# A change to a kernel

A Trainium2 kernel in Tile. Each change is traced through the code before it is run; then its result is given, and at the end why.

## The inputs

From the reference program:

~~~python
D_MODEL = 1024
BATCH = 1
SEQ = 256
DEPTH = 2
GRID_W = 64
CTX_LEN = 256
EPS = 1e-6
MLSTM_HEADS = 8
MLSTM_DQK = 64
MLSTM_DV = 64
MLSTM_CONV = 3
MLSTM_CHUNK = 64
DIFF_HEADS = 4
DIFF_DQK = 64
DIFF_DV = 128
ROPE_BASE = 10000.0
Q_BLOCK = 128
CONV_WIDTH = 31
D_FF = 2816
N_EXPERTS = 8
TOP_K = 2
D_FF_EXPERT = 2816
MOE_BLOCK = 128
MQK = MLSTM_HEADS * MLSTM_DQK
MV = MLSTM_HEADS * MLSTM_DV
MG = 4 * MLSTM_HEADS
DQK = DIFF_HEADS * 2 * DIFF_DQK
DVW = DIFF_HEADS * DIFF_DV
OFF_MQ = 0
OFF_MK = OFF_MQ + MQK
OFF_MV = OFF_MK + MQK
OFF_MO = OFF_MV + MV
OFF_MG = OFF_MO + MV
OFF_DQ = OFF_MG + MG
OFF_DK = OFF_DQ + DQK
OFF_DV = OFF_DK + DQK
IN0_WIDTH = OFF_DV + DVW
MIX0_WIDTH = MV + DVW
F32 = jnp.float32
CHUNK = 64
N_MIXERS = 2
MIX_WIDTH = D_MODEL // 2
SGU_CHUNK = 128
SGU_HEADS = 4
SGU_HEAD_DIM = MIX_WIDTH // SGU_HEADS
CONV_WIDTH_2 = 3
N_MEM = 256
XA_HEADS = 4
XA_HEAD_DIM = MIX_WIDTH // XA_HEADS
N_EXPERTS_2 = 16
N_GROUPS = 4
GROUP_SIZE = N_EXPERTS_2 // N_GROUPS
def setup_inputs(seed=0):
    out = dict(first_inputs(seed))
    for name, value in second_inputs(seed + 1).items():
        if name != "x":
            out[name + "_2"] = value
    return out
def setup_inputs(seed=0):
    import zlib
    import numpy as np
    out = dict(_drawn_inputs(seed))
    spreads = {}
    factors = {'sgu_ln_g_2': 5.386, 'sgu_ln_b_2': 15.381, 'sgu_b_2': 8.0}
    for name, (base, spread) in spreads.items():
        noise = np.random.default_rng([zlib.crc32(name.encode()), seed]).standard_normal(out[name].shape)
        drawn = base * np.exp(spread * noise) if base else spread * noise
        out[name] = jnp.asarray(drawn.astype(out[name].dtype))
    for name, factor in factors.items():
        out[name] = (out[name] * factor).astype(out[name].dtype)
    return out
~~~

## The kernel

This version passes the check below. Parts that the changes do not touch are left out, as marked.

~~~python
import math
from collections import deque
from contextlib import ExitStack, contextmanager
import numpy as np
import concourse.bass as bass
import concourse.tile as tile
from concourse import mybir
from concourse._compat import with_exitstack
F32 = mybir.dt.float32
F32R = mybir.dt.float32r
I32 = mybir.dt.int32
BF16 = mybir.dt.bfloat16
AF = mybir.ActivationFunctionType
OP = mybir.AluOpType
AX = mybir.AxisListType
PSUM = bass.MemoryType.PSUM
D = 1024
S = 256
KC = D // 128
FF = 2816
NE1 = 8
# ... lines 22 to 29 left out
FILL = (4, 5, 99, 0)
# ... lines 31 to 44 left out
COL, NCOL = layout([("c", 8), ("c_ctx", 8), ("pre0", 8), ("fpre0", 8), ("pre1", 8),
# ... lines 46 to 49 left out
ROW, NROW = layout([("mpost0", D), ("fpost0", D), ("mpost1", D), ("fpost1", D), ("mng", 512),
# ... lines 51 to 113 left out
    o, _ = COL["gateb"]
# ... lines 115 to 129 left out
class Net:
    def __init__(self, tc, t, out, part=None):
        self.tc, self.nc, self.t, self.out = tc, tc.nc, t, out
        self.part = part or ("l0", "l1", "b0", "b1")
# ... lines 134 to 140 left out
    def bank(self, name="pb", tag="b"):
        return self.psp.tile([128, 512], F32, tag=tag, name=name, bufs=self.banks[tag])
# ... lines 143 to 148 left out
    def row_to(self, name, b):
        o, n = ROW[name]
        for c in range(0, n, 512):
            w = min(512, n - c)
            r = self.rowp.tile([1, 512], F32, tag="row", name="row_" + name)
            self.nc.gpsimd.dma_start(r[:, :w], self.t["rowv"][0:1, o + c:o + c + w])
            self.nc.gpsimd.partition_broadcast(b[:, c:c + w], r[:, :w])
    def row(self, name, pool, tag):
        b = pool.tile([128, ROW[name][1]], F32, tag=tag, name="bc_" + name)
        self.row_to(name, b)
        return b
    def mm3(self, out, l, r, start, stop):
        mm = self.nc.tensor.matmul
        mm(out, l[0], r[0], start=start, stop=False, skip_group_check=True)
        mm(out, l[0], r[1], start=False, stop=False, skip_group_check=True)
        mm(out, l[1], r[0], start=False, stop=stop, skip_group_check=True)
    def raw(self, src, a, b):
        if self.primed:
            return self.primed.popleft()
        p = self.ring.popleft()
        self.ring.append(p)
        x = p.tile([128, a, b], F32, tag="raw", name="raw")
        self.nc.sync.dma_start(x, src)
        return x
# ... lines 173 to 200 left out
        return p.tile(shape, dt, tag="raw", name=name), p
    def wsplit(self, x):
        nc = self.nc
        _, a, b = x.shape
        s = 1024 // b
        r = []
        for k in range(0, a, s):
            p = self.wring.popleft()
            self.wring.append(p)
            w = p.tile([128, 2, s, b], F32R, tag="raw", name="wh")
            hi, lo = w[:, 0], w[:, 1]
            nc.scalar.activation(hi, x[:, k:k + s, :], AF.Copy)
            nc.vector.tensor_tensor(lo, x[:, k:k + s, :], hi.bitcast(F32), OP.subtract)
            r += [(hi[:, i, :], lo[:, i, :]) for i in range(s)]
        return r
    def table(self, func):
        return self.nc.scalar.activation(self.tbl, self.ones[:, 0:1], func)
# ... lines 218 to 220 left out
    def room(self):
        return self.wkp.tile([128, 512], F32, tag="room", name="room", bufs=2)
# ... lines 223 to 225 left out
    def after(self, *ins):
        with ExitStack() as es:
            for i in ins:
                es.enter_context(self.tc.issue_after(i.ins))
            yield
# ... lines 231 to 234 left out
            def tile(dt, q):
                return self.smp.tile([128, n], dt, tag=f"rs{n}{q}", name="rs" + q)
# ... lines 237 to 240 left out
        for _ in range(3):
# ... lines 242 to 265 left out
    def transpose4(self, srcs, name="tp", tag="b"):
        p = self.bank(name, tag)
        for i, s in enumerate(srcs):
            self.nc.tensor.transpose(p[:, i * 128:(i + 1) * 128], s, self.ident)
        return p
    def to_T(self, x, hi, lo, cols=slice(0, 256), scale=None, shift=None, k0=0, keep=None):
        nc = self.nc
        nk = x.shape[2] // 128
        for k2 in range(0, nk, 2):
            p = self.transpose4([x[:, tt, (k2 + i) * 128:(k2 + i + 1) * 128] for i in range(2) for tt in range(2)])
            if scale is None:
                pv = p.rearrange("p (k t) -> p k t", k=2)
                h = hi[:, k0 + k2:k0 + k2 + 2, cols]
                nc.scalar.activation(h, pv, AF.Copy)
                nc.vector.tensor_tensor(lo[:, k0 + k2:k0 + k2 + 2, cols], pv, h.bitcast(F32), OP.subtract)
                if keep is not None:
                    nc.vector.tensor_copy(keep[:, k0 + k2:k0 + k2 + 2, cols], pv)
            else:
                for i in range(2):
                    k = k2 + i
                    pv = p[:, i * 256:(i + 1) * 256]
                    v = self.room()[:, :256]
                    nc.scalar.activation(hi[:, k0 + k, cols], pv, AF.Identity, scale=scale[:, k:k + 1],
                                         bias=shift[:, k:k + 1])
                    nc.vector.tensor_scalar(v, pv, scale[:, k:k + 1], shift[:, k:k + 1], op0=OP.mult, op1=OP.add)
                    nc.vector.tensor_tensor(lo[:, k0 + k, cols], v, hi[:, k0 + k, cols].bitcast(F32), OP.subtract)
# ... lines 292 to 298 left out
    def steps_T(self, w, c0, xT, ntok, evac, n=512, tag="g"):
        per = 512 // ntok
        nb = n // 128
        ps = [self.bank("gT", tag) for _ in range(-(-nb // per))]
# ... lines 303 to 312 left out
    def steps_N(self, w, c0, xT, toks, evac, n=512):
        per = 512 // n
        toks = list(toks)
        ps = [self.bank("gN", "g") for _ in range(-(-len(toks) // per))]
        out = [ps[i // per][:, (i % per) * n:(i % per + 1) * n] for i in range(len(toks))]
        for k, wt in enumerate(self.wstream(w, c0, n)):
# ... lines 319 to 326 left out
        for _ in self.steps_T(*a, **kw):
            pass
        self.tick(tick)
    def gemm_N(self, *a, tick=0, **kw):
        for _ in self.steps_N(*a, **kw):
            pass
        self.tick(tick)
    def setup(self):
# ... lines 335 to 341 left out
        self.X = cp.tile([128, 2, D], F32, name="X")
        self.ones = cp.tile([128, 128], F32, name="ones")
# ... lines 344 to 355 left out
        for layer, g, dst, then in todo:
# ... lines 357 to 378 left out
    def tick(self, n):
        for _ in range(n):
            next(self.mods, None)
    def row_bcast(self, mrow, j, dst=None):
        r = self.rowp.tile([1, 512], F32, tag="row", name="mod_row")
# ... lines 384 to 388 left out
    def gate_rows(self, mrow, j0, post, dst):
        self.row_to(post, dst)
        for j in range(2):
            sl = slice(j * 512, (j + 1) * 512)
# ... lines 393 to 398 left out
    def norm_T(self, x, hi, lo, cols, sc, pool, tag="raw", bufs=1, fill=0):
        nc = self.nc
        r = self.rms_rstd(self.halved(x), D, EPS)
        self.fill(fill)
        xn = pool.tile([128, 2, D], F32, tag=tag, name="xn", bufs=bufs)
        for tt in range(2):
            nc.vector.tensor_scalar(xn[:, tt, :], x[:, tt, :], r[:, tt:tt + 1], None, op0=OP.mult)
        self.to_T(xn, hi, lo, cols, sc[0], sc[1])
    def resid(self, y, gp, yg):
        nc = self.nc
        def gated():
            for tt in range(2):
                for j in range(2):
                    nc.vector.tensor_tensor(yg[tt][j], y[tt][j], gp[:, j * 512:(j + 1) * 512], OP.mult)
        r = self.rms_rstd(y, D, EPS, gated)
        for tt in range(2):
            for j in range(2):
                x = self.X[:, tt, j * 512:(j + 1) * 512]
                last = nc.vector.scalar_tensor_tensor(x, yg[tt][j], r[:, tt:tt + 1], x, op0=OP.mult, op1=OP.add)
# ... lines 418 to 443 stand in the diff
        w = self.t["w_kv_2"][layer]
        m = self.kvs[layer].tile([128, 2, 1024], F32, tag="raw", name=f"mem{layer}")
        kT = m[:, 0, :].rearrange("p (h m) -> p h m", h=4)
        v = m[:, 1, :].rearrange("p (m d) -> p m d", m=2)
        self.kv[layer] = kT, v
        def ek(i, p):
            nc.scalar.activation(kT[:, i, :], p, AF.Copy)
        def ev(i, p):
            nc.scalar.activation(v[:, i, :], p, AF.Copy)
        yield from self.steps_T(w, 0, memT, 256, ek, 512)
        yield from self.steps_N(w, 512, memT, range(2), ev, 512)
    def fillers(self):
        mem = self.raw(self.t["mem_2"][0].rearrange("(t p) d -> p t d", p=128), 2, D)
        memT, self.memp = zip(*[self.take([128, KC, 256], F32R, "memT") for _ in range(2)])
        self.to_T(mem, memT[0], memT[1])
# ... lines 459 to 461 left out
    def fill(self, n):
        for _ in range(n):
            next(self.filler, None)
    def layer0(self):
        nc, t, tc = self.nc, self.t, self.tc
        X = self.X
        w_in = t["l0_w_in"]
        with ExitStack() as es:
            def open_pool(name):
                return es.enter_context(tc.tile_pool(name=name, bufs=1))
            lu, lp = open_pool("l0u"), open_pool("l0")
# ... lines 473 to 475 left out
            ctx = lp.tile([128, 2, D], F32, tag="E", name="ctxn", bufs=2)
# ... lines 477 to 481 left out
            gp = lp.tile([128, D], F32, name="gp0")
# ... lines 483 to 487 left out
            uT = [lu.tile([128, KC, 512], F32R, tag="uT" + n, name="uT" + n) for n in "hl"]
# ... lines 489 to 494 left out
            gtp = gts.enter_context(tc.tile_pool(name="l0g", bufs=1))
# ... lines 496 to 519 left out
            G = [gtp.tile([64, 512], F32, name=f"gate{i}") for i in range(6)]
# ... lines 521 to 597 left out
            hn = lp.tile([128, 2, 512], F32, name="hn")
            mks = (self.cst("maskf"), self.cst("maskb"))
            for h in range(8):
# ... lines 601 to 616 left out
                E = lp.tile([128, 2, 896], F32, tag="E", name="E", bufs=2)
# ... lines 618 to 636 left out
                pv = Mb
                for d in range(2):
# ... lines 639 to 642 left out
                    for tt in range(2):
                        nc.tensor.matmul(o[:, tt * 128:(tt + 1) * 128], vA[:, tt, h, :],
                                         E[:, d, 512 + tt * 128:640 + tt * 128], start=False, stop=False,
                                         skip_group_check=True)
                    nc.tensor.matmul(o[:, (1 - d) * 128:(2 - d) * 128], vA[:, d, h, :], E[:, d, 768:896],
                                     start=False, stop=True, skip_group_check=True)
                hT = lp.tile([65, 512], F32, tag="hT", name="mhT", bufs=1)
# ... lines 650 to 671 left out
            def rope(i, p, dst):
                w = p.shape[-1]
                nc.scalar.activation(dst[:, i, :w], p, AF.Copy)
                pp = self.bank("rope", "g")
                nc.tensor.matmul(pp[:, :256], perm, dst[:, i, 0:256], start=True, stop=True)
                tmp = lp.tile([128, 256], F32, tag="rope", name="ropet", bufs=2)
                nc.vector.tensor_tensor(tmp, pp[:, :256], sin, OP.mult)
                nc.vector.tensor_tensor(dst[:, i, 0:256], dst[:, i, 0:256], cos, OP.mult)
                nc.vector.tensor_tensor(dst[:, i, 0:256], dst[:, i, 0:256], tmp, OP.add)
            for q in range(2):
                self.gemm_T(w_in, 2592 + q * 256, uT, 512, lambda i, p: rope(2 * q + i, p, dk), 256, tick=2)
            self.gemm_T(w_in, 2080, uT, 256, lambda i, p: rope(i, p, dq), tick=3)
# ... lines 684 to 699 stand in the diff
                    mxs = lp.tile([128, 2], F32, tag="mxs", name="mxs", bufs=3)
                    for s in range(2):
                        sp = self.bank("sc", "g")
                        hs = slice(s * 64, (s + 1) * 64)
                        nc.tensor.matmul(sp, dq[hs, h, qt * 128:(qt + 1) * 128], dk[hs, h, :], start=True, stop=True)
                        nc.vector.tensor_reduce(mxs[:, s:s + 1], sp, AX.X, OP.max)
                        nc.vector.tensor_scalar(mxs[:, s:s + 1], mxs[:, s:s + 1], -0.125, None, op0=OP.mult)
                        nc.scalar.activation(e[:, s, :], sp, AF.Exp, bias=mxs[:, s:s + 1], scale=0.125,
                                             accum_out=rs[:, s:s + 1])
                    nc.vector.reciprocal(rs[:, 2:4], rs[:, 0:2])
# ... lines 710 to 712 left out
                    pt = self.transpose4([e[:, 0, i * 128:(i + 1) * 128] for i in range(4)], "pT")
                    pT = e[:, 2, :].rearrange("p (a b) -> p a b", a=4)
                    nc.scalar.activation(pT, pt.rearrange("p (a b) -> p a b", a=4), AF.Copy)
                    for kt in range(4):
                        nc.tensor.matmul(po[:, h * 128:(h + 1) * 128], pT[:, kt, :], dv[:, kt, h * 128:(h + 1) * 128],
                                         start=(kt == 0), stop=(kt == 3))
                r = self.head_rstd(po, 4, lp)
                pov = po.rearrange("p (h d) -> p h d", h=4)
# ... lines 721 to 740 stand in the diff
        nc = self.nc
        w = 512 // nh
        sq = self.room()
        nc.scalar.activation(sq, x, AF.Square)
        s = self.smp.tile([128, nh], F32, tag=f"hs{nh}", name="hs")
        nc.vector.tensor_reduce(s, sq.rearrange("p (h d) -> p h d", h=nh), AX.X, OP.add)
        v = self.smp.tile([128, nh], F32, tag=f"hv{nh}", name="hv")
        nc.vector.tensor_scalar(v, s, 1.0 / w, EPS, op0=OP.mult, op1=OP.add)
        return self.rsqrt(v)
    def ffn0(self, gpf, m1rows):
        nc, t, tc = self.nc, self.t, self.tc
        with tc.tile_pool(name="f0", bufs=1) as fp:
            self.mark("ffn")
            self.mods1(m1rows, fp, (1, 2))
            uT, uTp = zip(*[self.take([128, KC, 256], F32R, "fuT" + n) for n in "hl"])
            xnp = self.ring.popleft()
            self.norm_T(self.X, uT[0], uT[1], slice(0, 256), self.scale_cols(0, "fpre0", 0, 3, 4, "a_f0"), xnp)
            yp = [[self.bank(f"y{i}{j}", "g") for j in range(2)] for i in range(2)]
            w2v = t["l0_ffn_w2"].rearrange("(k p) n -> p k n", p=128)
            f0 = 0
            while f0 < FF:
                n = 256
                nb = n // 128
                hT = [fp.tile([128, 2, 256], F32R, tag="hT" + c, name="hT" + c, bufs=2) for c in "hl"]
                sl = fp.tile([128, 2, 256], F32, tag="sl", name="sl", bufs=2)
                def gate(i, p):
                    nc.scalar.activation(sl[:, i, :], p, AF.Silu)
# ... lines 768 to 772 left out
                for k2 in range(0, nb, 2):
                    kk = f0 // 128 + k2
                    w2 = self.wsplit(self.raw(w2v[:, kk:kk + 2, :], 2, D))
                    for k in range(2):
                        hi, lo = w2[k]
                        for tt in range(2):
                            ts = slice(tt * 128, (tt + 1) * 128)
                            for j in range(2):
                                js = slice(j * 512, (j + 1) * 512)
# ... lines 782 to 798 left out
    def conv1(self, mrow):
        nc, t, tc = self.nc, self.t, self.tc
        with tc.tile_pool(name="l1", bufs=1) as lp:
# ... lines 802 to 806 left out
            uT, uTp = zip(*[self.take([128, KC, 256], F32R, "cuT" + n) for n in "hl"])
            self.norm_T(self.X, uT[0], uT[1], slice(0, 256), self.scale_cols(1, "pre1", 0, 0, 1, "a_1"), lp, "sq", fill=8)
            hp = lp.tile([128, KC, 288], F32, tag="sq", name="hpad")
# ... lines 810 to 831 left out
            def conv_pe(i):
                wd = lp.tile([128, 32, 32], F32, tag="wd", name="wd", bufs=2)
# ... lines 834 to 841 left out
                    x = lp.tile([128, 284], F32, tag="shs", name="shs", bufs=6)
# ... lines 843 to 853 left out
            def behind(nv, np_):
                more = False
                for q, n in (("v", nv), ("p", np_)):
                    for _ in range(n):
                        while back[q] and next(back[q][0], 1):
# ... lines 859 to 861 left out
            for q in range(4):
                for c0, ev in ((0, ev_a), (1024, ev_g)):
                    for _ in self.steps_T(t["l1_conv_pw1_w"], c0 + q * 256, uT, 256, lambda i, p: ev(q * 2 + i, p), 256):
                        behind(BEHIND[0], BEHIND[1])
                if q == 1:
                    gp = lp.tile([128, D], F32, name="gp1")
                    self.gate_rows(mrow[1], 0, "mpost1", gp)
                    gpf = self.cp2.tile([128, D], F32, tag="gpf", name="gpf1")
                    self.gate_rows(mrow[2], 2, "fpost1", gpf)
                    fsc, fsh = self.moe_rows(mrow, lp)
# ... lines 872 to 879 stand in the diff
            self.fill(FILL[0])
            mu = lp.tile([128, 284], F32, tag="shs", name="mu", bufs=6)[:, 0:256]
            nc.scalar.mul(mu, pm[:, :256], 1.0 / D)
            sq = lp.tile([128, KC, 256], F32, tag="sq", name="sq")
            pq = self.bank("lnv")
            for k in range(KC):
                nc.vector.tensor_tensor(cv[:, k, :], cv[:, k, :], mu, OP.subtract)
                nc.scalar.activation(sq[:, k, :], cv[:, k, :], AF.Square)
                nc.tensor.matmul(pq[:, :256], self.ones, sq[:, k, :], start=(k == 0), stop=(k == KC - 1))
            self.fill(FILL[1])
            vr = lp.tile([128, 284], F32, tag="shs", name="vr", bufs=6)[:, 0:256]
            nc.vector.tensor_scalar(vr, pq[:, :256], 1.0 / D, EPS, op0=OP.mult, op1=OP.add)
            rs = self.rsqrt(vr, lambda dt, q: lp.tile([128, 284], dt, tag="shs", name="rs" + q, bufs=6)[:, 0:256])
            hT = [self.take([128, KC, 256], F32R, "chT" + n, p)[0] for n, p in zip("hl", uTp)]
            for k in range(KC):
                nc.vector.tensor_tensor(cv[:, k, :], cv[:, k, :], rs, OP.mult)
                nc.scalar.activation(sq[:, k, :], cv[:, k, :], AF.Silu, scale=self.colv("clg", k), bias=self.colv("clb", k))
                self.split(hT[0][:, k, :], hT[1][:, k, :], sq[:, k, :])
# ... lines 898 to 912 stand in the diff
            self.ring.extend(uTp)
            parts = [(tt, slice(j * 512, (j + 1) * 512)) for tt in range(2) for j in range(2)]
            def scaled():
# ... lines 916 to 924 stand in the diff
        g = sp.tile([128, D], F32, name="fsc")
        self.row_to("fpre1r", g)
        sh = sp.tile([128, D], F32, name="fsh")
        for j in range(2):
            sl = slice(j * 512, (j + 1) * 512)
# ... lines 930 to 952 stand in the diff
        return self.nc.scalar.activation(uh[0][:, tt, :], u[:, tt, :], AF.Copy)
    def low(self, uh, u, tt, j):
        js = slice(j * 512, (j + 1) * 512)
        return self.nc.vector.tensor_tensor(uh[1][:, tt, js], u[:, tt, js], uh[0][:, tt, js].bitcast(F32), OP.subtract)
    def rank(self, x, tie, pool, nm):
        nc = self.nc
        _, g, n = x.shape
        d = pool.tile([128, g, n, n], F32, name=nm + "d")
        rk = pool.tile([128, g, n], F32, name=nm + "rk")
        tv = tie.rearrange("p (a b) -> p a b", a=n)[:, None, :, :].to_broadcast([128, g, n, n])
        nc.vector.tensor_tensor(d, x[:, :, None, :].to_broadcast([128, g, n, n]),
                                x[:, :, :, None].to_broadcast([128, g, n, n]), OP.subtract)
        nc.vector.tensor_tensor(d, d, tv, OP.is_gt)
        nc.vector.tensor_reduce(rk, d, AX.X, OP.add)
        return rk
    def slot_counts(self, mask, E, slot):
        nc = self.nc
        p = self.bank("pos")
        bf, ones = self.zo[:, 0, :], self.zo[:, 1, :]
        nc.tensor.matmul(p[:, 0:E], bf, mask[:, 0, :], start=True, stop=True)
        nc.tensor.matmul(p[:, E:2 * E], ones, mask[:, 0, :], start=True, stop=False)
        nc.tensor.matmul(p[:, E:2 * E], bf, mask[:, 1, :], start=False, stop=True)
        nc.tensor.matmul(p[:, 2 * E:3 * E], ones, mask[:, 0, :], start=True, stop=False)
        nc.tensor.matmul(p[:, 2 * E:3 * E], ones, mask[:, 1, :], start=False, stop=True)
        nc.vector.scalar_tensor_tensor(slot, p[:, :2 * E].rearrange("p (t e) -> p t e", t=2), 1.0, mask, op0=OP.add, op1=OP.mult)
        return p[:, 2 * E:3 * E]
    def onehot1(self, mp, io, sl):
        oh = mp.tile([128, 2, 128], F32R, tag="oh", name="oh", bufs=2)
        self.nc.vector.tensor_tensor(oh, io[:, None, :].to_broadcast([128, 2, 128]),
                                     sl[:, :, None].to_broadcast([128, 2, 128]), OP.is_equal)
        return oh
    def moe(self, E, F, uh, oh0, G, slot, ci, w1, w3, w2, acc, mp):
        nc, tc = self.nc, self.tc
        iota = self.cst("iota")
        def onehot(io, sl):
            return self.onehot1(mp, io, sl)
        def gather(oh):
            xg = [mp.tile([128, KC, 128], F32R, tag="xg" + c, name="xg" + c, bufs=2) for c in "hl"]
            for k0 in range(0, KC, 4):
                xs, p = self.room(), self.bank("xs")
                for q in range(4):
                    nc.tensor.matmul(p, oh[:, q % 2, :], uh[q // 2][:, q % 2, k0 * 128:(k0 + 4) * 128],
                                     start=(q == 0), stop=(q == 3))
                (nc.scalar.copy if k0 else nc.vector.tensor_copy)(xs, p)
                pt = self.transpose4([xs[:, i * 128:(i + 1) * 128] for i in range(4)], "xg").rearrange("p (k t) -> p k t", k=4)
                h = xg[0][:, k0:k0 + 4, :]
                nc.scalar.activation(h, pt, AF.Copy)
                nc.vector.tensor_tensor(xg[1][:, k0:k0 + 4, :], pt, h.bitcast(F32), OP.subtract)
            return xg
        blocks = [(f, min(512, F - f)) for f in range(0, F, 512)]
        class Job:
            def __init__(j, w1e, w3e, w2e, oh, gcol, first):
                j.w1, j.w3, j.w2 = w1e, w3e, w2e.rearrange("(k p) n -> p k n", p=128)
                j.oh, j.gcol, j.first = oh, gcol, first
                j.xg = gather(oh)
                j.oht = transposed(oh.bitcast(F32))
                j.y = None
                j.h = {}
            def up(j, i, w):
                f0, n = blocks[i]
                p = self.bank("up")
                for k, wt in enumerate(self.wstream((j.w1, j.w3)[w], f0, n)):
                    self.mm3(p[:, :n], (j.xg[0][:, k, :], j.xg[1][:, k, :]), wt, k == 0, k == KC - 1)
                if w == 0:
                    j.h[i] = mp.tile([128, 512], F32, tag="h", name="h", bufs=2)
                    nc.scalar.activation(j.h[i][:, :n], p[:, :n], AF.Silu)
                else:
                    nc.vector.tensor_tensor(j.h[i][:, :n], p[:, :n], j.h[i][:, :n], OP.mult)
            def down(j, i):
# ... lines 1022 to 1025 left out
                pt = self.transpose4([h[:, q * 128:(q + 1) * 128] for q in range(n // 128)], "hT")
                hT = [mp.tile([128, 512], F32R, tag="hT" + c, name="hT" + c, bufs=2) for c in "hl"]
                nc.scalar.activation(hT[0][:, :n], pt[:, :n], AF.Copy)
                nc.vector.tensor_tensor(hT[1][:, :n], pt[:, :n], hT[0][:, :n].bitcast(F32), OP.subtract)
                for k2 in range(0, n // 128, 2):
                    kk = f0 // 128 + k2
                    w2 = self.wsplit(self.raw(j.w2[:, kk:kk + 2, :], 2, D))
                    for k in range(2):
                        hi, lo = w2[k]
                        ks = slice((k2 + k) * 128, (k2 + k + 1) * 128)
                        for q in range(2):
                            js = slice(q * 512, (q + 1) * 512)
                            self.mm3(j.y[q], (hT[0][:, ks], hT[1][:, ks]), (hi[:, js], lo[:, js]),
                                     kk + k == 0, kk + k == F // 128 - 1)
            def combine(j):
                for q in range(2):
                    y = [mp.tile([128, 512], F32R, tag="y" + c, name="y" + c, bufs=2) for c in "hl"]
                    self.split(y[0], y[1], j.y[q])
                    for tt in range(2):
                        js = slice(q * 512, (q + 1) * 512)
# ... lines 1046 to 1086 left out
        with self.aside(), tc.If(cnt > self.CAP):
            with tc.For_i(0, E, 1) as ei:
                nc.vector.tensor_scalar(ecur, ecur, 1.0, None, op0=OP.add)
                sel = mp.tile([128, E], F32, name="osel")
                nc.vector.tensor_scalar(sel, self.cst("eid")[:, :E], ecur, None, op0=OP.is_equal)
                pc = mp.tile([128, 2, 2], F32, name="opc")
                junk = mp.tile([128, E], F32, name="ojunk")
                for tt in range(2):
                    for i, src in enumerate((slot, G)):
# ... lines 1096 to 1098 left out
                for i in range(nb):
                    j.up(i, 0)
                    j.up(i, 1)
                    j.down(i)
                j.combine()
    def moe_layer1(self, gpf):
        nc, t, tc = self.nc, self.t, self.tc
# ... lines 1106 to 1127 stand in the diff
                nc.vector.scalar_tensor_tensor(s1[:, i], rk, float(i), lg, op0=OP.is_equal, op1=OP.mult)
            nc.vector.tensor_reduce(l1, s1, AX.X, OP.add)
# ... lines 1130 to 1151 stand in the diff
    def ln_rows(self, gname, bname, gb):
        self.row_to(gname, gb[:, 0, :])
        self.row_to(bname, gb[:, 1, :])
    def ln_stats(self, st, z, tt, j):
        self.nc.vector.bn_stats(st[:, tt, j, :], z[:, tt, j * 512:(j + 1) * 512])
    def ln_room(self):
        return self.smp.tile([128, 2, 2, 6], F32, tag="bst", name="bst")
    def layer_norm(self, st, z, gb, dst, tts=(0, 1)):
        nc = self.nc
        nt, nb = len(tts), z.shape[2] // 512
        mv = self.smp.tile([128, nt, 2], F32, tag=f"bmv{nt}", name="bmv")
        for i, tt in enumerate(tts):
            nc.vector.bn_aggr(mv[:, i, :], st[:, tt, 0:nb, :])
        v = self.smp.tile([128, nt], F32, tag=f"lnv{nt}", name="lnvv")
        nc.vector.tensor_scalar(v, mv[:, :, 1], LN_EPS, None, op0=OP.add)
        r = self.rsqrt(v)
        parts = [(i, tt, slice(j * 512, (j + 1) * 512)) for i, tt in enumerate(tts) for j in range(nb)]
        for i, tt, js in parts:
            nc.vector.scalar_tensor_tensor(z[:, tt, js], z[:, tt, js], mv[:, i, 0:1], gb[:, 0, js],
                                           op0=OP.subtract, op1=OP.mult)
        for i, tt, js in parts:
            nc.vector.scalar_tensor_tensor(dst[:, tt, js], z[:, tt, js], r[:, i:i + 1], gb[:, 1, js],
                                           op0=OP.mult, op1=OP.add)
    def cross(self, qT, kv, mixT, lp):
# ... lines 1176 to 1178 left out
        for h in range(4):
            ps = self.bank("xs")
# ... lines 1181 to 1194 left out
            pt = self.transpose4([p[:, tt, m * 128:(m + 1) * 128] for m in range(2) for tt in range(2)], "xpT")
# ... lines 1196 to 1202 left out
    def block2(self, layer):
        nc, t, tc = self.nc, self.t, self.tc
        X = self.X
        with tc.tile_pool(name=f"b{layer}", bufs=1) as lp:
# ... lines 1207 to 1210 left out
            mixT, mixp = zip(*[self.take([128, KC, 256], F32R, "mT" + n) for n in "hl"])
# ... lines 1212 to 1216 left out
            if layer == 0:
# ... lines 1218 to 1247 left out
                for h in range(4):
                    hs = slice(h * 128, (h + 1) * 128)
                    p = self.bank("sgu")
                    pv = p[:, :256].rearrange("p (t d) -> p t d", t=2)
# ... lines 1252 to 1254 left out
            else:
# ... lines 1256 to 1272 left out
                xs = self.cross(qT, kv, mixT, lp)
# ... lines 1274 to 1285 left out
            for i, j, p in wo:
                sl = slice(j * 512, (j + 1) * 512)
# ... lines 1288 to 1296 left out
    def moe2(self, layer, mp, utp, hp):
        nc, t, tc = self.nc, self.t, self.tc
        X, E = self.X, NE2
        self.mark("route2")
        acc, rb = X, self.rb
        uT, _ = self.take([128, KC, 256], F32, "uTf", utp)
        self.ring.append(utp)
        uh = [self.take([128, 2, D], F32R, "muh" + n, p)[0] for n, p in zip("hl", hp)]
# ... lines 1305 to 1307 left out
        def onehot(slots, n, base=0):
            m, b, io = 64 * n, base % 128, iota[base // 128]
            oh = mp.tile([128, 2, 128], F32R, tag="oh", name="oh", bufs=2)
            if slots.shape[2] < n:
                nc.vector.tensor_tensor(oh[:, :, :m], io[:, None, b:b + m].to_broadcast([128, 2, m]),
                                        slots.to_broadcast([128, 2, m]), OP.is_equal)
            else:
                nc.vector.tensor_tensor(oh[:, :, :m].rearrange("p t (n s) -> p t n s", n=n),
                                        io[:, None, None, b:b + 64].to_broadcast([128, 2, n, 64]),
                                        slots[:, :, :, None].to_broadcast([128, 2, n, 64]), OP.is_equal)
# ... lines 1318 to 1324 stand in the diff
            self.low(uh, X, 0, 1)
            nc.vector.tensor_tensor(sel, sc, rb[:, None, :].to_broadcast([128, 2, E]), OP.add)
            sg = sel.rearrange("p t (g e) -> p (t g) e", g=4)
            rk = self.rank(sg, self.cst("tie4"), mp, "re")
            ts = mp.tile([128, 8, 4], F32, name="ts")
            nc.vector.scalar_tensor_tensor(ts, rk, 2.0, sg, op0=OP.is_lt, op1=OP.mult)
            gs = mp.tile([128, 2, 4], F32, name="gs")
            nc.vector.tensor_reduce(gs.rearrange("p t g -> p (t g)"), ts, AX.X, OP.add)
            top = mp.tile([128, 8, 4], F32, name="top")
            nc.vector.tensor_scalar(top, rk, 2.0, None, op0=OP.is_lt)
            gr = self.rank(gs, self.cst("tie4"), mp, "rg")
            mask = mp.tile([128, 2, E], BF16, name="mask")
            nc.vector.scalar_tensor_tensor(mask.rearrange("p t (g e) -> p (t g) e", g=4),
                                           gr.rearrange("p t g -> p (t g)")[:, :, None].to_broadcast([128, 8, 4]), 0.0, top,
                                           op0=OP.is_equal, op1=OP.mult)
            V = mp.tile([128, 5, E], F32, name="V")
            slot, G = V[:, 0:2, :], V[:, 2:4, :]
            n = self.slot_counts(mask, E, slot)
            oh0 = onehot(slot[:, :, 0:2], 2)
# ... lines 1344 to 1346 left out
        wg, wu, wd = t["w_gate_2"][layer], t["w_up_2"][layer], t["w_down_2"][layer]
        def gather(oh, n):
            m = 64 * n
            xs = self.cp2.tile([128, D], F32, tag="gpf", name="xs")
            for j in range(2):
                js = slice(j * 512, (j + 1) * 512)
# ... lines 1353 to 1356 left out
            xg = mp.tile([128, KC, 128], F32, tag="xg", name="xg", bufs=2)
# ... lines 1358 to 1364 left out
        def batch(xg, oh, gates, n=2):
# ... lines 1366 to 1379 left out
        def up(w1, w3, xs, h):
            v = [w.rearrange("(k p) n -> p k n", p=128) for w in (w1, w3)]
            ps = [self.bank("up2", "g") for _ in xs]
# ... lines 1383 to 1394 left out
        def room():
            return mp.tile([128, 512], F32, tag="h2", name="h2", bufs=2)
# ... lines 1397 to 1419 left out
                yg = [self.wkp.tile([128, 512], F32R, tag="room", name="y" + c, bufs=2) for c in "hl"]
# ... lines 1421 to 1449 left out
        cm = mp.tile([128, 5], F32, name="cm")
# ... lines 1451 to 1462 left out
        nc.vector.scalar_tensor_tensor(idf, isx, float(PBIG), idt, op0=OP.mult, op1=OP.subtract)
# ... lines 1464 to 1475 left out
        for tt in range(2):
# ... lines 1477 to 1537 left out
        part = self.part
# ... lines 1539 to 1558 left out
            self.rwt = self.kvp.tile([128, 512], F32, name="rwt")
# ... lines 1560 to 1562 left out
            nc.gpsimd.tensor_copy(self.zo[:, 0, :], self.cst("before"))
# ... lines 1564 to 1585 left out
def build(tc, t, out, part=None):
# ... lines 1587 to 1607 left out
~~~

## The check

Each version is built for the chip and then run in the instruction-level simulator with its race detector on. The run must end, and the outputs must be finite and agree with the reference within bounds. A version can fail by a data race, a semaphore race, a deadlock, NaN or inf, wrong values, a read of memory that it has not written, or a refusal by the build. The simulator fills memory that was never written with NaN and refuses most reads of bytes that still belong to an earlier tile. Tile gives a tile its slot at its first write; tiles of one tag take their slots in the order in which the code first writes them, while other ready work may be reordered; a deadlock over slots is found when the kernel is built. The race detector takes semaphore waits and drains, with what follows from them, as order. Queue order serves between TensorE's matmuls and transposes, except in the row-tile case below; on another engine it does not order a compute instruction's write after an earlier compute instruction's read, whatever the distance. It also counts as data races, when nothing orders them, two engines on one PSUM bank and 32-partition quadrant, reads included; two matmuls from different row tiles of one tiling mode into one bank and quadrant; and two Pool instructions in which different Q7 cores both read or both write the same 16 partitions, the cores being counted from each operand's start partition. A wait on an engine's compute instruction covers its earlier compute instructions. Most reads of SBUF or PSUM bytes last written under another tensor's name are refused, padding included.

## Change 1, to the kernel above

~~~diff
--- before.py
+++ after.py
@@ -418,26 +418,29 @@
         return last
     def halved(self, x):
         return [[x[:, tt, j * 512:(j + 1) * 512] for j in range(2)] for tt in range(2)]
-    def w_out(self, w, mixT, evac):
-        for j in range(2):
-            self.gemm_N(w, j * 512, mixT, range(2), lambda i, p, j=j: evac(i, j, p))
-    def w_out_steps(self, w, mixT):
+    def w_out_steps(self, w, mixT, half=1, bias=None):
+        one, two = ((half * 4, half * 4 + 2), (4 - half * 4, 6 - half * 4))
         v = w.rearrange("(k p) n -> p k n", p=128)
         ps = [[self.bank(f"o{tt}{j}", "g") for j in range(2)] for tt in range(2)]
         def part(k, tt, j, wt):
             ts, js = slice(tt * 128, (tt + 1) * 128), slice(j * 512, (j + 1) * 512)
-            self.mm3(ps[tt][j], (mixT[0][:, k, ts], mixT[1][:, k, ts]), (wt[0][:, js], wt[1][:, js]), k == 4, k == 3)
-        for k in (4, 6):
+            self.mm3(ps[tt][j], (mixT[0][:, k, ts], mixT[1][:, k, ts]), (wt[0][:, js], wt[1][:, js]),
+                     k == one[0] and bias is None, k == two[1] + 1)
+        if bias is not None:
+            for tt in range(2):
+                for j in range(2):
+                    self.nc.tensor.matmul(ps[tt][j], self.ones[0:1, :], bias[:, j * 512:(j + 1) * 512], start=True, stop=False)
+        for k in one:
             for q, wt in enumerate(self.wsplit(self.raw(v[:, k:k + 2, :], 2, D))):
                 for tt in range(2):
                     for j in range(2):
                         part(k + q, tt, j, wt)
         yield
-        wts = [wt for k in (0, 2) for wt in self.wsplit(self.raw(v[:, k:k + 2, :], 2, D))]
+        wts = [wt for k in two for wt in self.wsplit(self.raw(v[:, k:k + 2, :], 2, D))]
         for tt in range(2):
             for j in range(2):
                 for k, wt in enumerate(wts):
-                    part(k, tt, j, wt)
+                    part(two[0] + k, tt, j, wt)
                 yield tt, j, ps[tt][j]
     def mem_kv(self, layer, memT):
         nc = self.nc
@@ -684,16 +687,26 @@
             for q in range(2):
                 self.gemm_N(w_in, 3104 + q * 256, uT, range(4),
                             lambda i, p: nc.scalar.activation(dv[:, i, q * 256:(q + 1) * 256], p, AF.Copy), 256, tick=2)
-            og = lp.tile([128, 2, 512], F32, name="og")
-            mng = self.row("mng", lp, "mng")
-            def ev_o(i, p):
-                nc.scalar.activation(og[:, i, :], p, AF.Sigmoid)
-                nc.vector.tensor_tensor(og[:, i, :], og[:, i, :], mng, OP.mult)
-            self.gemm_N(w_in, 1536, uT, range(2), ev_o, tick=3)
             self.mark("diff")
-            dng = self.row("dng", lp, "mng")
+            dng = self.row("dng", lp, "dng")
+            def gate():
+                og = lp.tile([128, 2, 512], F32, name="og")
+                mng = self.row("mng", lp, "mng")
+                def ev_o(i, p):
+                    nc.scalar.activation(og[:, i, :], p, AF.Sigmoid)
+                    nc.vector.tensor_tensor(og[:, i, :], og[:, i, :], mng, OP.mult)
+                self.gemm_N(w_in, 1536, uT, range(2), ev_o, tick=3)
+                for tt in range(2):
+                    r = self.head_rstd(hn[:, tt, :], 8, lp)
+                    hv = hn[:, tt, :].rearrange("p (h d) -> p h d", h=8)
+                    nc.vector.tensor_tensor(hv, hv, r[:, :, None].to_broadcast([128, 8, 64]), OP.mult)
+                    nc.vector.tensor_tensor(hn[:, tt, :], hn[:, tt, :], og[:, tt, :], OP.mult)
+                self.to_T(hn, mixT[0], mixT[1], k0=0)
+            mixT = [lu.tile([128, KC, 256], F32R, tag="uT" + n, name="mixT" + n) for n in "hl"]
             mixh = lp.tile([128, 2, 512], F32, name="mixd")
             for qt in range(2):
+                if qt:
+                    gate()
                 po = self.bank("po")
                 for h in range(4):
                     e, rs = lp0.tile([128, 3, 512], F32, tag="E", name="de", bufs=2), lp.tile([128, 4], F32, tag="rs", name="rs", bufs=3)
@@ -721,20 +734,14 @@
                 mv = mixh[:, qt, :].rearrange("p (h d) -> p h d", h=4)
                 nc.vector.tensor_tensor(mv, pov, r[:, :, None].to_broadcast([128, 4, 128]), OP.mult)
                 nc.vector.scalar_tensor_tensor(mixh[:, qt, :], mixh[:, qt, :], 1.0 - LAM0, dng, op0=OP.mult, op1=OP.mult)
-            for tt in range(2):
-                r = self.head_rstd(hn[:, tt, :], 8, lp)
-                hv = hn[:, tt, :].rearrange("p (h d) -> p h d", h=8)
-                nc.vector.tensor_tensor(hv, hv, r[:, :, None].to_broadcast([128, 8, 64]), OP.mult)
-                nc.vector.tensor_tensor(hn[:, tt, :], hn[:, tt, :], og[:, tt, :], OP.mult)
             self.mark("wout")
             self.tick(99)
-            mixT = [lu.tile([128, KC, 256], F32R, tag="uT" + n, name="mixT" + n) for n in "hl"]
-            self.to_T(hn, mixT[0], mixT[1], k0=0)
+            w_out = self.w_out_steps(t["l0_w_out"], mixT, 0)
+            next(w_out)
             self.to_T(mixh, mixT[0], mixT[1], k0=4)
             ys = [[None, None], [None, None]]
-            def ev(i, j, p):
-                ys[i][j] = p
-            self.w_out(t["l0_w_out"], mixT, ev)
+            for tt, j, p in w_out:
+                ys[tt][j] = p
             self.resid(ys, gp, self.halved(lp0.tile([128, 2, D], F32, tag="E", name="yg", bufs=2)))
         return gpf
     def head_rstd(self, x, nh, pool):
@@ -872,8 +879,10 @@
             while behind(BEHIND[2], BEHIND[3]):
                 self.fill(FILL[3])
             self.mark("cln")
-            pwb = lp.tile([128, D], F32, tag="wd", name="pwb", bufs=2)
-            self.row_to("pw2b", pwb)
+            pwb = lp.tile([128, D], F32, tag="wd", name="pwb", bufs=2)[0:1, :]
+            o, n = ROW["pw2b"]
+            nc.gpsimd.dma_start(pwb, t["rowv"][:, o:o + n])
+            cf = self.logits_T(fsh, lp)
             pm = self.bank("lnm")
             for k in range(KC):
                 nc.tensor.matmul(pm[:, :256], self.ones, cv[:, k, :], start=(k == 0), stop=(k == KC - 1))
@@ -898,15 +907,16 @@
             self.ring.append(cvp)
             self.mark("pw2")
             ysb = lp.tile([128, 2, D], F32, tag="sq", name="ysb")
-            def ev(i, j, p):
-                sl = slice(j * 512, (j + 1) * 512)
-                nc.vector.tensor_tensor(ysb[:, i, sl], p, pwb[:, sl], OP.add)
-            self.w_out(t["l1_conv_pw2_w"], hT, ev)
-            self.fill(FILL[2])
+            y = [[None, None], [None, None]]
+            w_out = self.w_out_steps(t["l1_conv_pw2_w"], hT, bias=pwb)
+            next(w_out)
+            for tt, j, p in w_out:
+                y[tt][j] = p
             self.route = ExitStack()
             self.route.enter_context(self.ordered())
             tc.keep_in_program_order(self.table(AF.Exp))
-            self.resid(self.halved(ysb), gp, self.halved(ysb))
+            self.resid(y, gp, self.halved(ysb))
+            self.fill(99)
             self.mark("route1")
             u, self.u1p = self.take([128, 2, D], F32, "macc", self.ring.pop())
             self.u1 = u
@@ -916,9 +926,15 @@
                 for tt, js in parts:
                     nc.vector.tensor_tensor(u[:, tt, js], self.X[:, tt, js], fsc[:, js], OP.mult)
             r = self.rms_rstd(self.halved(self.X), D, EPS, scaled)
+            uT = lp.tile([128, KC, 256], F32, tag="sq", name="uTf")
+            lt = lp.tile([128, 284], F32, tag="shs", name="logT", bufs=6)[:, 0:256]
+            pl = self.logits(u, self.rwt[:, 0:256], NE1, lt, lambda k: uT[:, k:k + 4, :], nc.scalar.copy)
             for tt, js in parts:
                 nc.vector.scalar_tensor_tensor(u[:, tt, js], u[:, tt, js], r[:, tt:tt + 1], fsh[:, js],
                                                op0=OP.mult, op1=OP.add)
+            self.lg1 = self.smp.tile([128, 2, NE1], F32, name="lg1")
+            for tt in range(2):
+                nc.vector.scalar_tensor_tensor(self.lg1[:, tt, :], pl[:, tt, :], r[:, tt:tt + 1], cf, op0=OP.mult, op1=OP.add)
         return gpf
     def moe_rows(self, mrow, sp):
         nc = self.nc
@@ -930,23 +946,35 @@
             self.row_bcast(mrow[1], 2 + j, sh[:, sl])
             nc.vector.scalar_tensor_tensor(g[:, sl], self.row_bcast(mrow[2], j), 1.0, g[:, sl], op0=OP.add, op1=OP.mult)
         return g, sh
-    def logits(self, u, rw, E, pool, uT, then):
+    def logits_T(self, row, pool):
+        nc = self.nc
+        rw = self.rwt[:, 0:256].rearrange("p (k e) -> p k e", k=KC)
+        p = self.bank("rowl")
+        for k4 in (0, 4):
+            w = self.room()
+            nc.vector.tensor_copy(w, self.transpose4([row[:, (k4 + i) * 128:(k4 + i + 1) * 128] for i in range(4)]))
+            for i in range(4):
+                nc.tensor.matmul(p[:, 0:NE1], w[:, i * 128:(i + 1) * 128], rw[:, k4 + i, 0:NE1], start=(k4 + i == 0), stop=(k4 + i == KC - 1))
+        c = self.smp.tile([128, NE1], F32, name="rowl")
+        nc.vector.tensor_copy(c, p[:, 0:NE1])
+        return c
+    def logits(self, u, rw, E, lt, uT, last, then=None):
         nc = self.nc
         r = rw.rearrange("p (k e) -> p k e", k=KC)
-        lt = pool.tile([128, 256], F32, name="logT")
         pl = self.bank("logit")
         for tt in range(2):
             ts = slice(tt * 128, (tt + 1) * 128)
             for k4 in (0, 4):
                 p = self.transpose4([u[:, tt, (k4 + i) * 128:(k4 + i + 1) * 128] for i in range(4)])
-                (nc.vector.tensor_copy if tt and k4 else nc.scalar.copy)(uT(k4)[:, :, ts], p.rearrange("p (k t) -> p k t", k=4))
+                (last if tt and k4 else nc.scalar.copy)(uT(k4)[:, :, ts], p.rearrange("p (k t) -> p k t", k=4))
             pt = self.bank("logT")
             for k in range(KC):
                 o = slice((k % 4) * 32, (k % 4) * 32 + 32)
                 nc.tensor.matmul(pt[o, :128], r[:, k, :], uT(k - k % 4)[:, k % 4, ts], start=(k < 4), stop=(k >= 4),
                                  tile_position=(0, (k % 4) * 32), skip_group_check=True)
-            then(tt)
-            (nc.vector.tensor_copy if tt else nc.scalar.copy)(lt[:, ts], pt[:, :128])
+            if then:
+                then(tt)
+            (last if tt else nc.scalar.copy)(lt[:, ts], pt[:, :128])
             nc.tensor.matmul(pl[:, tt * E:(tt + 1) * E], lt[:, ts], self.cst("m32")[:, :E], start=True, stop=True)
         return pl[:, :2 * E].rearrange("p (t e) -> p t e", t=2)
     def high(self, uh, u, tt):
@@ -1106,22 +1134,16 @@
         E = NE1
         with tc.tile_pool(name="m1", bufs=1) as mp:
             u = acc = self.u1
+            lg = self.lg1
             uh = [self.take([128, 2, D], F32R, "muh" + n, p)[0] for n, p in zip("hl", self.memp)]
-            uT = [mp.tile([128, KC // 2, 256], F32, tag="xgh", name="uTf", bufs=2) for _ in range(2)]
-            pl = self.logits(u, self.rwt[:, 0:256], E, mp, lambda k: uT[k // 4],
-                             lambda tt: self.low(uh, u, 0, 0) if tt else self.high(uh, u, 0))
-            lg = mp.tile([128, 2, E], F32, name="lg")
-            self.low(uh, u, 0, 1)
-            self.high(uh, u, 1)
-            nc.vector.tensor_copy(lg, pl)
+            for tt in range(2):
+                self.high(uh, u, tt)
             rk = self.rank(lg, self.cst("tie8"), mp, "r1")
             mask = mp.tile([128, 2, E], BF16, name="mask")
             nc.vector.tensor_scalar(mask, rk, 2.0, None, op0=OP.is_lt)
             slot = mp.tile([128, 2, E], F32, name="slot")
             n = self.slot_counts(mask, E, slot)
             oh0 = self.onehot1(mp, self.cst("iota"), slot[:, :, 0])
-            for j in range(2):
-                self.low(uh, u, 1, j)
             s1 = mp.tile([128, 2, 2, E], F32, name="s1")
             l1 = mp.tile([128, 2, 2], F32, name="l1")
             for i in range(2):
@@ -1130,22 +1152,24 @@
             g = mp.tile([128, 2, 2], F32, name="g12")
             nc.vector.tensor_tensor(l1[:, 1], l1[:, 1], l1[:, 0], OP.subtract)
             nc.scalar.activation(g[:, 1], l1[:, 1], AF.Exp)
-            last = self.table(AF.Silu)
+            self.table(AF.Silu)
+            for tt in range(2):
+                for j in range(2):
+                    self.low(uh, u, tt, j)
             cm = mp.tile([128, 1], F32, name="cmax")
             ci = mp.tile([128, 1], I32, name="cmaxi")
             nc.vector.tensor_reduce(cm, n, AX.X, OP.max)
             self.route.close()
-            with self.after(last):
-                nc.vector.tensor_copy(ci, cm)
-                nc.vector.tensor_scalar(g[:, 0], g[:, 1], 1.0, None, op0=OP.add)
-                nc.vector.reciprocal(g[:, 0], g[:, 0])
-                nc.vector.tensor_tensor(g[:, 1], g[:, 1], g[:, 0], OP.mult)
-                G = mp.tile([128, 2, E], F32, name="G")
-                for i in range(2):
-                    nc.vector.scalar_tensor_tensor(s1[:, i], rk, float(i), g[:, i, :, None].to_broadcast([128, 2, E]),
-                                                   op0=OP.is_equal, op1=OP.mult)
-                nc.vector.tensor_tensor(G, s1[:, 0], s1[:, 1], OP.add)
-                self.moe(E, FF, uh, oh0, G, slot, ci, t["l1_moe_w1"], t["l1_moe_w3"], t["l1_moe_w2"], acc, mp)
+            nc.vector.tensor_copy(ci, cm)
+            nc.vector.tensor_scalar(g[:, 0], g[:, 1], 1.0, None, op0=OP.add)
+            nc.vector.reciprocal(g[:, 0], g[:, 0])
+            nc.vector.tensor_tensor(g[:, 1], g[:, 1], g[:, 0], OP.mult)
+            G = mp.tile([128, 2, E], F32, name="G")
+            for i in range(2):
+                nc.vector.scalar_tensor_tensor(s1[:, i], rk, float(i), g[:, i, :, None].to_broadcast([128, 2, E]),
+                                               op0=OP.is_equal, op1=OP.mult)
+            nc.vector.tensor_tensor(G, s1[:, 0], s1[:, 1], OP.add)
+            self.moe(E, FF, uh, oh0, G, slot, ci, t["l1_moe_w1"], t["l1_moe_w3"], t["l1_moe_w2"], acc, mp)
             self.resid(self.halved(acc), gpf, self.halved(acc))
         self.ring.extend((self.u1p, *self.memp))
         self.ring.extend(self.wring)
@@ -1318,7 +1342,9 @@
             return oh
         with self.ordered():
             tc.keep_in_program_order(self.table(AF.Sigmoid))
-            pl = self.logits(X, self.rwt[:, 256:512], E, mp, lambda k: uT[:, k:k + 4, :], lambda tt: self.low(uh, X, 0, 0) if tt else self.high(uh, X, 0))
+            lt = mp.tile([128, 256], F32, name="logT")
+            pl = self.logits(X, self.rwt[:, 256:512], E, lt, lambda k: uT[:, k:k + 4, :], nc.vector.tensor_copy,
+                             lambda tt: self.low(uh, X, 0, 0) if tt else self.high(uh, X, 0))
             nc.scalar.activation(sc, pl, AF.Sigmoid)
             self.table(AF.Silu)
             self.high(uh, X, 1)
~~~

### Trace

1. Hunks in the diff's order.
   - `w_out` goes. `w_out_steps` gains `half` and `bias`, and takes four banks of tag "g".
   - `layer0`: `og`, `mng` and the hn half move into `gate()` at qt=1. `dng` gets its own tag, `mixT` (tags uTh, uTl) is declared earlier, and the out projection uses `w_out_steps(..., 0)`.
   - `conv1`: `pwb` becomes one row, and `logits_T(fsh)` is added.
   - `conv1`: pw2 runs through `w_out_steps` with a bias, `resid` reads PSUM, and `self.fill(FILL[2])` becomes `self.fill(99)` after `resid`, inside `ordered()`.
   - `conv1`: logits are taken on the unnormalised `u`, into `lg1`.
   - `moe_layer1`: reads `lg1`, regroups `high` and `low`, and drops `after(last)`.
   - `moe2`: passes `lt` and `last`.

2. Are the k indices right?
   - half=1 gives one=(4,6), two=(0,2), start at k=4, stop at k=3.
   - half=0 gives one=(0,2), two=(4,6), start at 0, stop at 7.
   - `part(two[0] + k...)` with k=0..3 covers 0..3 or 4..7. Each bank gets eight k with one opening and one closing, so the indices hold.

3. Is the bias matmul legal?
   - lhsT is `self.ones[0:1, :]`, [1,128]. rhs is `bias[:, j*512:...]`, [1,512], F32, both at partition 0.
   - Output is 512 fp32, one bank. It has start=True, and the k==4 matmul then has start=False because `bias is None` is false.
   - The Trainium skill's PSUM page says start clears the bits of the whole bank and later matmuls add. The sum is bias plus product, and row 0 of `pwb` is DMA-written under its own name first.

4. Does `mixT` overwrite `uT` too soon?
   - It takes its slot at first write, in `self.to_T(hn, mixT[0], ...)`. The last `uT` reader, `self.gemm_N(w_in, 1536, uT, ...)`, is traced before that in the same `gate()`.
   - `next(w_out)` reads k 0..3, written by `to_T(hn)` with k0=0. k 4..7 are written before the loop resumes. The layer0 order closes.

5. Is the layer-1 logit algebra right?
   - Before: (u·r + fsh)·W, where u = X·fsc.
   - After: `pl[:, tt, :]` times r plus `cf`. `cf` comes from `logits_T`: `row` is a broadcast row, its transposes hold fsh[d] in every column, and the matmul over eight k chunks gives sum fsh[d]·W[d,e] on all 128 partitions.
   - `rw[:, k4+i, 0:NE1]` is [128,8], and 256/8 = 32 columns per k. The values agree apart from rounding.

6. Slots of tag "sq" (one buffer) run xn, hpad, sq, ysb, uTf.
   - `ysb` is first written in `gated`, after the last split of `sq`. `uTf` is first written in `logits`, after `resid` has read `ysb`.
   - `logT` uses "shs" with six slots, and `rs` has been read by then. `lg1` has one PSUM input per instruction.
   - `u` is rewritten only after the transposes have read it, an edge that tile tracking supplies. No stale read appears.

7. Does removing `after(last)` drop a needed wait? It added only same-engine ordering edges for table placement. Data edges g→reciprocal→G remain.

8. Does `w_out_steps` need too many split slots? `wts` holds four `wsplit` tiles before the first matmul of the second half. The length of `wring` in l0 and l1 is left out, so this stays open.

9. How many "g" banks are live at pw2?
   - The old `w_out` ran `gemm_N` for j=0 (two banks), evacuated into `ysb`, then ran j=1: two live at a time, with the adds outside `ordered()`.
   - The new call takes `ps = [[self.bank(f"o{tt}{j}", "g") ...]]`, four banks, and holds them until `resid` reads y.

10. Where does the filler stand then?
   - Printed fills in `conv1`: `fill=8` in `norm_T`, `FILL[0]`=4, `FILL[1]`=5, `FILL[3]`=0. That is 17 steps.
   - `mem_kv` runs `steps_T(..., 512)` on 256 tokens: per=2, nb=4, two "g" banks. Then `steps_N(w, 512, memT, range(2), ev, 512)`: per=1, two "g" banks.
   - The yield lines are left out, but both loop over KC=8 chunks and are used as steppers. One yield per chunk gives 16 per layer.
   - Step 8 is T k=7, step 16 is N k=7, and step 17 opens T of layer 1 at k=0. With an extra yield after `to_T` counted in the 17, step 17 is N k=7. In the first layout two "g" banks have been written and their readers are still to come.

11. Who releases those two banks?
   - The evacuations are `nc.scalar.activation(kT[:, i, :], p, AF.Copy)` or the `v` form, traced by the next fill.
   - Formerly `self.fill(FILL[2])` was outside `ordered()`, and the two live banks of `w_out` plus two of the filler made four.
   - Now `self.fill(99)` is traced after `self.resid(y, ...)` and inside `self.ordered()`. Its ScalarE and VectorE work (weight splits and evacuations) is kept behind the work of `resid`.
   - `resid` needs all four `ps` banks, while two more are held by the filler: six.

12. Are there six "g" banks?
   - `self.banks` is left out. PSUM has eight banks. `ffn0` holds four "g" as `y{i}{j}`, and the `tag` argument of `steps_T` lets other gemms use "b". Tag "b" serves transposes, `pl`, `logT`, `po` and the row statistics, which suits a 4/4 split.
   - With four, the third `ps` bank waits for a filler bank. That bank is freed by an activation kept behind `resid`, and `resid` waits for the third `ps` bank. The circle closes at build. With six "g" banks it would not.

13. Weighing.
   - Indices, bias, algebra and the "sq" and "uT" slots close. The riskiest place is the four "g" banks taken while the filler is suspended with two, its remainder moved behind `resid` in ordered code. A second slot risk is four live `wring` tiles.
   - Both lead to a circular wait over slots, found when the kernel is built. The doubt lies in the left-out bank count and yields. The forecast is a deadlock, with a pass as the serious alternative.

Verdict before the run: it deadlocks (chance of passing: 46 in 100).

### Result

The version deadlocked.

~~~text
DeadlockException: Deadlock detected!
Tile raw_15067 (needed by I-15068, InstDMACopy from kernel.py::171) is waiting for a slot of tag 'raw' (without tag= or offset=, a tile's tag is its name) of pool 'kv0' (bufs=1); all of that tag's slots are held by mem0_4835.
Tile row_slb_14255 (needed by I-14256, InstDMACopy from kernel.py::154) is waiting for a slot of tag 'row' of pool 'rows' (bufs=1); all of that tag's slots are held by row_slg_14252.
Tile raw_6746 (needed by I-6747, InstDMACopy from kernel.py::171) is waiting for a slot of tag 'raw' (without tag= or offset=, a tile's tag is its name) of pool 'slot5' (bufs=1); all of that tag's slots are held by raw_6256.
Tile raw_6766 (needed by I-6767, InstDMACopy from kernel.py::171) is waiting for a slot of tag 'raw' (without tag= or offset=, a tile's tag is its name) of pool 'slot2' (bufs=1); all of that tag's slots are held by raw_6264.
Tile raw_6788 (needed by I-6789, InstDMACopy from kernel.py::171) is waiting for a slot of tag 'raw' (without tag= or offset=, a tile's tag is its name) of pool 'slot4' (bufs=1); all of that tag's slots are held by raw_6395.
Tile raw_6808 (needed by I-6809, InstDMACopy from kernel.py::171) is waiting for a slot of tag 'raw' (without tag= or offset=, a tile's tag is its name) of pool 'raw0' (bufs=1); all of that tag's slots are held by raw_6457.
Tile wh_6258 (needed by I-6259, InstActivation from kernel.py::212) is waiting for a slot of tag 'raw' of pool 'slot10' (bufs=1); all of that tag's slots are held by wh_6194.
Tile o10_6186 (needed by I-6190, InstMatmult from kernel.py::432) is waiting for a slot of tag 'g' of pool 'ps1' (bufs=4); all of that tag's slots are held by gT_6108, gT_6109, o00_6184, o01_6185.
Tile raw_6841 (needed by I-6842, InstDMACopy from kernel.py::171) is waiting for a slot of tag 'raw' (without tag= or offset=, a tile's tag is its name) of pool 'rawb0' (bufs=1); all of that tag's slots are held by chTh_6147.
[cut]
~~~

## Trying a fix

Steps 11 and 12 found it: pool `ps1` has four "g" slots; suspended filler tiles gT_6108 and gT_6109 plus o00_6184 and o01_6185 fill them, so o10_6186 waits. The filler can finish before `w_out_steps` opens its banks; merely leaving `ordered()` would be too late.

~~~diff
--- before.py
+++ after.py
@@ -909,4 +909,5 @@
             ysb = lp.tile([128, 2, D], F32, tag="sq", name="ysb")
             y = [[None, None], [None, None]]
+            self.fill(99)
             w_out = self.w_out_steps(t["l1_conv_pw2_w"], hT, bias=pwb)
             next(w_out)
@@ -917,5 +918,4 @@
             tc.keep_in_program_order(self.table(AF.Exp))
             self.resid(y, gp, self.halved(ysb))
-            self.fill(99)
             self.mark("route1")
             u, self.u1p = self.take([128, 2, D], F32, "macc", self.ring.pop())
~~~

The filler needs at most two "g" banks at a time and now evacuates them before the four output banks are written. The four split tiles of `wts` match a `wring` of likely four, since wh_6258 meets wh_6194 four tiles on. `cvp` is back in the ring after its last reader. The remaining risk is a fault behind this one: the pool that `self.ring.pop()` now gives, the F32 bias opening an F32R group, or rounding of the new logits. Chance of passing: 82 in 100.

The patched version stopped with an error in the simulator.

~~~text
RuntimeError: Attempt to read from psum tensor o00_6348 but that data is in the middle of an accumulation group. 
~~~

### A second try, on top of the first

The slot deadlock is gone, so the first cause held; the simulator now reaches a fault that it hid. It refuses a read of PSUM tensor `o00_6348`, one of the four `ps` banks that `resid` reads. In change 1 the bias matmul opens the bank with `start=True, stop=False` and without `skip_group_check`. The closing matmul at k=3 comes from `mm3`, which passes `skip_group_check=True`. The indices do close, yet the read finds a group open, so the likely reason is that an unchecked stop does not end a checked group. The bias can therefore complete its own one-matmul group with `stop=True`; the Trainium skill's PSUM page gives that flag no effect on the written-bits, so `mm3` still adds. This needs no further check skipped. No other printed group mixes the two kinds.

~~~diff
--- before.py
+++ after.py
@@ -430,5 +430,5 @@
             for tt in range(2):
                 for j in range(2):
-                    self.nc.tensor.matmul(ps[tt][j], self.ones[0:1, :], bias[:, j * 512:(j + 1) * 512], start=True, stop=False)
+                    self.nc.tensor.matmul(ps[tt][j], self.ones[0:1, :], bias[:, j * 512:(j + 1) * 512], start=True, stop=True)
         for k in one:
             for q, wt in enumerate(self.wsplit(self.raw(v[:, k:k + 2, :], 2, D))):
~~~

The bias leaves no checked group open, and its written-bits stay set over the whole bank, so the 24 matmuls of `mm3` per bank add onto it as the unbiased calls add among themselves. The risks are that the simulator also tracks the `mm3` matmuls in a way that the left-out opener does not show, and that the later logit path fails on values or order. The first is small, the second untested. Chance of passing: 80 in 100.

The patched version passed the check.

The pass confirms the count and order of the "g" banks and that no read now meets an open group, though the patched version was not run on a chip. Moving `self.fill(99)` cures the deadlock: the filler's evacuations are now traced before the output projection instead of behind `resid`. The second edit only re-marks the bias group: that flag changes neither the sum nor the written-bits, so it quiets the simulator's refusal. The change's purpose stays.

## Why change 1 failed

The rule comes from the check: tiles of one tag are first written in code order, so a tile must not wait for a slot whose last reader depends on work behind that tile. Before the change, `w_out` held two "g" banks per j, and 2 + 2 fitted in four.

The second rule comes from the run: the simulator refuses a read of data whose checked group is open. The old pw2 had no bias matmul to mix with the others; the lines in which `steps_N` issues its matmuls are left out.

On a chip. The build stops while the instructions are being ordered, so no program exists and nothing reaches a chip.

The trace in hindsight. The forecast was right. Steps 9 to 12 decided it: four `ps` banks beside a filler suspended with two, so that "the third `ps` bank waits for a filler bank". Step 12 guessed the 4/4 split and step 10 the yields; the message settles bufs=4 for "g" and, by the names gT, that a `steps_T` was suspended, which excludes that step 17 is N k=7. Step 11 rested on `ordered()`, whose body is left out. Step 8's four live `wring` tiles were left as they are, and the patched version passed, so they are no fault alone, and step 13's "Both lead to a circular wait over slots" is false of them. Step 3 is right about the sum but did not ask about `skip_group_check`, which `mm3` passes and the bias matmul does not; the first try's run showed the simulator refusing the read.

To carry over. When a step starts to hold more PSUM banks of a tag at once, and a suspended generator's remaining work is traced behind it, add the generator's unreleased banks to the new ones and compare with the tag's bufs. When a matmul joins a group, compare its group flags with those of the matmul that closes it.
